# A change to a kernel

A Trainium2 kernel in Tile for eight cores. Each change is traced through the code before it is run; then its result is given, and at the end why.

## The inputs

From the reference program:

~~~python
D_MODEL = 1024
BATCH = 1
SEQ = 2048
DEPTH = 1
N_MIXERS = 4
MIXER_WIDTH = D_MODEL // 4
D_MIX = N_MIXERS * MIXER_WIDTH
SGU_HEADS = 4
SGU_CHUNK = 128
S5_GROUP = 16
S5_GROUPS = MIXER_WIDTH // S5_GROUP
S5_STATE = 64
S5_DT_MIN = 1e-3
S5_DT_MAX = 1e-1
LRU_HEADS = 4
LRU_CONV = 4
LRU_C = 8.0
FOX_HEADS = 4
FOX_HEAD_DIM = MIXER_WIDTH // FOX_HEADS
ATTN_BLOCK = 128
D_FF = 4 * D_MODEL
RMS_EPS = 1e-6
D_IN_PROJ = 8 * MIXER_WIDTH + FOX_HEADS
kernel_name = "hybrid_parallel_heads_sgu_s5_rglru_fox"
_first_inputs = setup_float32
_narrow_inputs = setup_float32
~~~

The reference program's inputs, by name, type and shape, before any split over the cores:

~~~text
x: bfloat16 [1, 2048, 1024]
norm1_g: bfloat16 [1, 1024]
w_in: bfloat16 [1, 1024, 2052]
sgu_norm_g: bfloat16 [1, 256]
sgu_w: bfloat16 [1, 4, 128, 128]
sgu_b: bfloat16 [1, 4, 128]
s5_lambda_re: bfloat16 [1, 16, 64]
s5_lambda_im: bfloat16 [1, 16, 64]
s5_log_dt: bfloat16 [1, 16]
s5_b_re: bfloat16 [1, 16, 64, 16]
s5_b_im: bfloat16 [1, 16, 64, 16]
s5_c_re: bfloat16 [1, 16, 16, 64]
s5_c_im: bfloat16 [1, 16, 16, 64]
s5_d: bfloat16 [1, 256]
s5_glu_w: bfloat16 [1, 256, 256]
s5_glu_b: bfloat16 [1, 256]
lru_conv_w: bfloat16 [1, 4, 256]
lru_conv_b: bfloat16 [1, 256]
lru_wa: bfloat16 [1, 4, 64, 64]
lru_ba: bfloat16 [1, 4, 64]
lru_wx: bfloat16 [1, 4, 64, 64]
lru_bx: bfloat16 [1, 4, 64]
lru_lambda: bfloat16 [1, 256]
fox_fgate_b: bfloat16 [1, 4]
mix_norm_g: bfloat16 [1, 1024]
w_out: bfloat16 [1, 1024, 1024]
norm2_g: bfloat16 [1, 1024]
w_mlp_in: bfloat16 [1, 1024, 4096]
w_mlp_out: bfloat16 [1, 4096, 1024]
final_g: bfloat16 [1024]
~~~

## The kernel

This version passes the check below. Parts that the changes do not touch are left out, as marked.

~~~python
import numpy as np
import ml_dtypes
import concourse.bass as bass
from concourse import mybir
from concourse.libnrt import PhysicalAddress, get_dma_mask_from_physical, logical_to_physical_core_id
BF = mybir.dt.bfloat16
F32 = mybir.dt.float32
AF = mybir.ActivationFunctionType
ALU = mybir.AluOpType
AX = mybir.AxisListType
EIGHT = ("core_a", "core_b", "hbm")
G8 = [list(range(8))]
EPS = 1e-6
NEG = -1.0e30
TWO_PI = 6.2831850
ONE2 = float(np.uint32(0x3F803F80).view(np.float32))
def input_shard_spec():
    return {
        "x": (None, EIGHT, None),
        "s5_lambda_re": (None, EIGHT, None),
        "s5_lambda_im": (None, EIGHT, None),
        "s5_log_dt": (None, EIGHT),
        "s5_b_re": (None, EIGHT, None, None),
        "s5_b_im": (None, EIGHT, None, None),
        "s5_c_re": (None, EIGHT, None, None),
        "s5_c_im": (None, EIGHT, None, None),
        "s5_d": (None, EIGHT),
    }
def _tables():
# ... lines 30 to 41 left out
    for r in range(8):
        a, b = (tri, full) if r // 4 == 0 else (zero, tri)
        masks[r] = np.concatenate([a, b, a.T, b.T], axis=1)
    grid = np.concatenate([np.arange(17), 16 * np.arange(128)]).astype(np.float32)
    grid = np.broadcast_to(grid, (128, 145)).copy()
    return ident, onehot, masks.astype(bf), grid
class Lazy:
    def __init__(self, make, parent=None):
        self.make, self.parent, self.real = make, parent, None
    def get(self):
        if self.real is None:
            self.real = self.make() if self.parent is None else self.make(self.parent.get())
        return self.real
    def __getitem__(self, key):
        return Lazy(lambda t: t[key], self)
    def __getattr__(self, name):
        if name not in ("rearrange", "unsqueeze", "broadcast_to", "bitcast"):
            raise AttributeError(name)
        return lambda *a, **k: Lazy(lambda t: getattr(t, name)(*a, **k), self)
    def root(self):
        return self if self.parent is None else self.parent.root()
def real(x):
    return x.get() if isinstance(x, Lazy) else x
class Pools:
    def __init__(self, pool, rotate):
        self.pool, self.rotate = pool, rotate
    def tile(self, shape, dt, **kw):
        def make():
            if kw.get("bufs", 1) == 2:
                return self.pool.tile(shape, dt, name=kw["name"], tag=self.rotate(kw["tag"]))
            return self.pool.tile(shape, dt, **kw)
        t = Lazy(make)
        t.tag, t.bufs = kw.get("tag"), kw.get("bufs", 1)
        return t
class Step:
    def __init__(self, eng, run, outs, ins, name, func=None):
        self.eng, self.run, self.outs, self.ins, self.name, self.func = eng, run, outs, ins, name, func
        self.result = None
class Steps:
    def __init__(self, warm):
        self.steps, self.warm = [], warm
    def add(self, eng, run, outs=(), ins=(), name="", func=None):
        self.steps.append(Step(eng, run, list(outs), list(ins), name, func))
        return self.steps[-1]
    def issue(self, order):
        before = None
        for i in order if order is not None else range(len(self.steps)):
            if i < 0:
                self.warm(i, i != before)
            else:
                st = self.steps[i]
                st.result = st.run()
            before = i
class Engine:
    def __init__(self, steps, eng, name):
        self._steps, self._eng, self._name = steps, eng, name
    def __getattr__(self, op):
        def call(*a, **k):
            def run():
                return getattr(self._eng, op)(*[real(x) for x in a], **{n: real(x) for n, x in k.items()})
            outs = [x for x in a[:1]] + [k[n] for n in ("accum_out",) if n in k]
            ins_ = [x for x in a[1:]] + [x for n, x in k.items() if n != "accum_out"]
            func = next((str(x) for x in a if isinstance(x, AF)), None)
            return self._steps.add(self._name, run, outs, ins_, op, func)
        return call
ORDER = [
# ... lines 108 to 137 left out
LAST = None
def kernel(tc, ins, outs):
    global LAST
    nc = tc.nc
    V, S, T, P, SY = nc.vector, nc.scalar, nc.tensor, nc.gpsimd, nc.sync
# ... lines 143 to 149 left out
    with es:
# ... lines 151 to 153 left out
        sb = mixs.enter_context(tc.sbuf_pool(name="mix", bufs=1))
# ... lines 155 to 160 left out
        def rotate(tag):
            turn[tag] = 1 - turn.get(tag, 1)
            return "%s%d" % (tag, turn[tag])
        def mm(shape, dt=F32, name="mm"):
            return psM.tile(shape, dt, name=name, tag=rotate("mm"))
        def sm(shape, dt=F32, name="sm"):
            return psS.tile(shape, dt, name=name, tag="sm")
        def st(shape, dt=F32, name="st"):
            return psA.tile(shape, dt, name=name, tag=rotate("st"))
        def pt_(shape, dt=F32, name="pt"):
            return psB.tile(shape, dt, name=name, tag=rotate("pt"))
        def po_(shape, dt=F32, name="po"):
            return psO.tile(shape, dt, name=name, tag="po")
        man = es.enter_context(tc.manual_schedule(engines={mybir.EngineType.PE, mybir.EngineType.DVE, mybir.EngineType.Activation, mybir.EngineType.SP}))
        chain = []
        def dep(later, earlier):
            tc.add_manual_dep(later.ins, earlier.ins.name,
                              mybir.DependencyInfo(mybir.DependencyClass.Sync, mybir.DependencyReason.DATA),
                              reason="pace")
        def paced(out, in_, depth=3, after=None):
            i = SY.dma_start(out, in_)
            if len(chain) >= depth:
                dep(i, chain[-depth])
            if after is not None:
                dep(i, after)
            chain.append(i)
            return i
        def flat(ap):
            return ap.flatten()
        xt = pers.tile([128, 2, 1024], BF, name="xt")
# ... lines 191 to 193 left out
        ident = pers.tile([128, 128], BF, name="ident")
        S.dma_start(ident[:], ident_d[:])
        grow = sb.tile([8, 128], BF, name="grow")
        S.dma_start(grow[:], flat(ins["norm1_g"][:]).rearrange("(r f) -> r f", f=128))
        lre = sb.tile([128, 1], BF, name="lre")
        lim = sb.tile([128, 1], BF, name="lim")
        ldt = sb.tile([128, 1], BF, name="ldt")
        grid = sb.tile([128, 145], F32, name="grid")
        w_in = ins["w_in"][0].rearrange("(k p) n -> p k n", p=128)
        win = winp.tile([128, 8, 2052], BF, name="win")
        for k4 in range(2):
            SY.dma_start(ldt[64 * k4:64 * k4 + 64, :], ins["s5_log_dt"][0:1, k4:k4 + 1].broadcast_to([64, 1]))
            lo, hi = ((1792, 2052), (1536, 1792))[k4]
            paced(win[:, :, lo:hi], w_in[:, :, lo:hi])
            if k4 == 0:
                SY.dma_start(lim[:], flat(ins["s5_lambda_im"][:]).unsqueeze(1))
                SY.dma_start(grid[:], grid_d[:])
        SY.dma_start(lre[:], flat(ins["s5_lambda_re"][:]).unsqueeze(1))
        bfb = sb.tile([128, 4], BF, name="bfb")
        lamc = sb.tile([128, 2], BF, name="lamc")
        braw = sb.tile([128, 2, 16], BF, name="braw")
        craw = sb.tile([32, 2, 2, 64], BF, name="craw")
        drow = sb.tile([32, 1], BF, name="drow")
        oneh = pers.tile([128, 24], F32, name="oneh")
# ... lines 218 to 228 left out
        ]
        for lo, hi in ((1280, 1536), (768, 1024), (512, 768), (1024, 1280), (0, 256), (256, 512)):
            paced(win[:, :, lo:hi], w_in[:, :, lo:hi])
            for _ in range(3):
                if small:
                    SY.dma_start(*small.pop(0))
        NV = 36
        vrow = sb.tile([NV, 128], BF, name="vrow")
# ... lines 237 to 242 left out
        masks = sb.tile([128, 512], BF, name="masks")
        SY.dma_start(masks[:], masks_d[bass.ds(pid, 1), :, :].rearrange("o p f -> (o p) f"))
        wg = sb.tile([128, 2, 2, 128], BF, name="wg")
        P.memset(wg[:], 0.0)
        for j, n in enumerate(("lru_wa", "lru_wx")):
            for hh in range(2):
                SY.dma_start(wg[64 * hh:64 * hh + 64, j, :, 64 * hh:64 * hh + 64],
                             ins[n][0].rearrange("(t e) i j -> e i t j", e=2)[hh])
        sgw = sb.tile([128, 4, 128], BF, name="sgw")
        SY.dma_start(sgw[:], ins["sgu_w"][0].rearrange("h t s -> t h s"))
        sgg = sb.tile([128, 256], BF, name="sgg")
        SY.dma_start(sgg[:], ins["sgu_norm_g"][0:1, :].broadcast_to([128, 256]))
        glw = sb.tile([128, 2, 256], BF, name="glw")
        SY.dma_start(glw[:], ins["s5_glu_w"][0].rearrange("(k p) n -> p k n", p=128))
        glb = sb.tile([1, 256], BF, name="glb")
        SY.dma_start(glb[:], ins["s5_glu_b"][0:1, :])
        onec = pers.tile([128, 1], F32, name="onec")
        V.memset(onec[:], 1.0)
        mhalf = pers.tile([128, 2], F32, name="mhalf")
        V.memset(mhalf[:], -0.5)
        onesb = pers.tile([128, 128], BF, name="onesb")
        V.memset(onesb[:], 1.0)
        triu = sb.tile([128, 128], BF, name="triu")
        P.affine_select(triu[:], onesb[:], [[1, 128]], ALU.is_ge, 0.0, base=0, channel_multiplier=-1)
        kaug = sb.tile([98, 8, 256], BF, name="kaug")
        qaug = sb.tile([98, 8, 128], BF, name="qaug")
        vaug = sb.tile([128, 8, 2, 80], BF, name="vaug")
        ust = sb.tile([128, 2052], BF, name="ust")
        mx = sb.tile([128, 8, 4], F32, name="mx")
        s5s = sb.tile([128, 2, 130], BF, name="s5s")
        P.memset(vaug[:, :, :, 64:65], 1.0)
        gt = sb.tile([128, 16, 32], BF, name="gt")
        ca = sb.tile([128, 2, 17, 32], BF, name="ca")
        wst = sb.tile([128, 2, 16, 32], BF, name="wst")
        bbb = sb.tile([128, 2, 32], BF, name="bbb")
# ... lines 278 to 283 left out
        def warm(kind, new):
            if new:
                wps[kind] = (po_, sm, mm, st, pt_)[-1 - kind]([128, 256], F32, "wps")
            w = real(wps[kind])
            T0.matmul(w[:], lhsT=onesb[:], rhs=onesb[:].unsqueeze(1).broadcast_to([128, 2, 128]), start=True, stop=True)
        steps = Steps(warm)
        LAST = steps
        T0, V0, S0, P0, sb0 = T, V, S, P, sb
        T, V, S, P = (Engine(steps, e, n) for e, n in ((T, "PE"), (V, "DVE"), (S, "ACT"), (P, "POOL")))
        sb = Pools(sb0, rotate)
        def lazy_ps(f, tag, bufs):
            def tile(shape, dt=F32, name=tag):
                t = Lazy(lambda: f(shape, dt, name))
                t.tag, t.bufs = "ps_" + tag, bufs
                return t
            return tile
        ps0 = (mm, sm, st, pt_, po_)
        mm, sm, st, pt_, po_ = (lazy_ps(f, n, c) for f, n, c in ((mm, "mm", 2), (sm, "sm", 1), (st, "st", 2), (pt_, "pt", 2), (po_, "po", 1)))
        def exchange(stream, outs_, sends):
            def run():
                o = [real(x) for x in outs_]
                with tc.collective(replica_groups=G8, shared_outs=o, sems=1, stream=stream) as cc:
                    inc = 0
                    for dst, src, kw in sends:
                        inc += cc.remote_dma_broadcast_einops(real(dst), real(src), remote_sem=cc.sems[0], **kw)
                    cc.wait_inc(cc.sems[0], inc, acquire=o)
            return steps.add("CC", run, list(outs_), [x for _, x, _ in sends], stream)
        junk = pers.tile([128, 1024], BF, name="junk")
        junk2 = sb.tile([128, 256], BF, name="junk2")
        hx = sb.tile([128, 2, 1024], BF, name="hx", tag="hx")
        def rstd(ssn, n, name):
            r = sb.tile([128, n], F32, name=name + "_r")
            V.tensor_scalar(r[:], ssn, EPS, None, ALU.add)
            P.tensor_tensor(r[:], r[:], mhalf[:, 0:n], ALU.pow)
            return r
        def f32copy(src, shape, name):
            t = sb.tile(shape, F32, name=name)
            V.tensor_copy(t[:], src)
            return t
        ss1 = sb.tile([128, 4], F32, name="ss1")
# ... lines 324 to 327 left out
        for b in range(2):
            r = sb.tile([128, 1], F32, name="n1%d_r" % b)
            V.scalar_tensor_tensor(r[:], ss1[:, 2 * b:2 * b + 1], EPS, ss1[:, 2 * b + 1:2 * b + 2], ALU.add, ALU.add)
            P.tensor_tensor(r[:], r[:], mhalf[:, 0:1], ALU.pow)
            r1.append(r)
        r1p = [s for s in steps.steps if s.eng == "POOL"][-1]
        def clear(tile):
            def run():
                i = P0.memset(tile[:], 0.0)
                tc.add_manual_dep(i.ins, r1p.result.ins.name,
                                  mybir.DependencyInfo(mybir.DependencyClass.NoSync, mybir.DependencyReason.DATA), reason="after norm1")
                return i
            steps.add("POOL", run, [tile[:]], [r1[1][:]], "memset")
# ... lines 341 to 343 left out
        dtt = sb.tile([128, 1], F32, name="dtt")
# ... lines 345 to 347 left out
        g1 = sb.tile([128, 8], F32, name="g1")
        V.tensor_copy(g1[:], pg1[:])
        thp = sb.tile([128, 1], F32, name="thp")
        V.tensor_scalar(thp[:], limf[:], dtt[:], 1.0 / (2.0 * np.pi), ALU.mult, ALU.mult)
        tph = sb.tile([128, 2, 145], F32, name="tph")
# ... lines 353 to 355 left out
        rnd = sb.tile([128, 2, 145], F32, name="rnd")
        MAGIC = 12582912.0
# ... lines 358 to 361 left out
        sc = sb.tile([128, 2, 145], F32, name="sc")
        S.activation(sc[:], tph[:], AF.Sin, scale=TWO_PI)
        hT = sb.tile([128, 8, 256], BF, name="hT")
        for b in range(2):
            for half in range(2):
                pt = (st if half == 0 else pt_)([128, 4, 128], BF, name="pt")
                for k in range(4):
                    kk = half * 4 + k
                    T.transpose(pt[:, k, :], hx[:, b, kk * 128:kk * 128 + 128], ident[:])
                if half == 0:
                    g = g1[:, half * 4:half * 4 + 4].unsqueeze(2).broadcast_to([128, 4, 128])
                    V.tensor_tensor(hT[:, half * 4:half * 4 + 4, b * 128:b * 128 + 128], pt[:], g, ALU.mult)
                else:
                    for k in range(4):
                        kk = half * 4 + k
                        S.mul(hT[:, kk, 128 * b:128 * b + 128], pt[:, k, :], g1[:, kk:kk + 1])
        lref = f32copy(lre[:], [128, 1], "lref")
        xdt = sb.tile([128, 1], F32, name="xdt")
        V.tensor_tensor(xdt[:], lref[:], dtt[:], ALU.mult)
        magt = sb.tile([128, 17], F32, name="magt")
        S.activation(magt[:], grid[:, 0:17], AF.Exp, scale=xdt[:])
        den = sb.tile([128, 1], F32, name="den")
# ... lines 384 to 388 left out
        fyl = sb.tile([128, 10], F32, name="fyl")
        V.tensor_copy(fyl[:, 8:10], lamc[:])
        fy = fyl[:, 0:8].rearrange("p (b h) -> p b h", b=2)
        src_k = sb.tile([64, 2, 4, 256], BF, name="src_k")
        src_q = sb.tile([64, 2, 4, 128], BF, name="src_q")
        src_v = sb.tile([128, 2, 4, 2, 64], BF, name="src_v")
        def proj(lo):
            pk = mm([128, 256], name="pk")
            for k in range(8):
                T.matmul(pk[:], lhsT=win[:, k, lo:lo + 128], rhs=hT[:, k, :], start=k == 0, stop=k == 7)
            return pk
        def do_k(t):
            pk = proj(1536 + 128 * t)
            for hh in range(2):
                half = pk[64 * hh:64 * hh + 64, :]
                if t == 0:
                    S.copy(src_k[:, :, hh, :], half.unsqueeze(1).broadcast_to([64, 2, 256]))
                else:
                    V.tensor_copy(src_k[:, 0, 2 + hh, :], half)
            if t == 1:
                V.tensor_copy(src_k[:, 1, 2:4, :], src_k[:, 0, 2:4, :])
        def do_v(b):
            pvv = mm([128, 260], name="pvv")
            for k in range(8):
                T.matmul(pvv[:], lhsT=hT[:, k, 128 * b:128 * b + 128], rhs=win[:, k, 1792:2052], start=k == 0, stop=k == 7)
            V.tensor_tensor(fy[:, b, :], pvv[:, 256:260], bfb[:], ALU.add)
            pv4 = pvv[:, 0:256].rearrange("p (h c) -> p h c", h=4)
            V.tensor_copy(src_v[:, 0, :, b, :], pv4)
            return pv4
        def do_q(t):
            pq = proj(1280 + 128 * t)
            for hh in range(2):
                src = pq[64 * hh:64 * hh + 64, :].rearrange("p (b f) -> p b f", b=2)
                if t == 1:
                    V.tensor_scalar(src_q[:, :, 2 * t + hh, :], src, 0.125, None, ALU.mult)
                else:
                    S.mul(src_q[:, :, 2 * t + hh, :], src, 0.125)
        pvA = do_v(0)
        pvB = do_v(1)
        fa = sb.tile([128, 10], F32, name="fa")
        V.scalar_tensor_tensor(fa[:], fyl[:], -1.0, fyl[:], ALU.mult, ALU.max)
        fm = sb.tile([128, 10], F32, name="fm")
        V.tensor_scalar(fm[:], fyl[:], -1.0, 0.0, ALU.mult, ALU.max)
        fe = sb.tile([128, 10], F32, name="fe")
        S.activation(fe[:], fa[:], AF.Exp, scale=-1.0)
        fl = sb.tile([128, 10], F32, name="fl")
# ... lines 435 to 439 left out
        ar = sb.tile([128, 17], F32, name="ar")
        ai = sb.tile([128, 17], F32, name="ai")
# ... lines 442 to 444 left out
        fspl = sb.tile([128, 10], F32, name="fspl")
        V.tensor_tensor(fspl[:], fm[:], fl[:], ALU.add)
        fp3 = sb.tile([128, 3, 8], BF, name="fp3")
        frem = sb.tile([128, 2, 8], F32, name="frem")
# ... lines 449 to 457 left out
        pcum = po_([128, 2, 8], name="pcum")
        for c, w in enumerate((triu, onesb)):
            for j in range(3):
                T.matmul(pcum[:, c, :], lhsT=w[:], rhs=fp3[:, j, :], start=j == 0, stop=j == 2)
        fcum = sb.tile([128, 16], F32, name="fcum")
        ftot = sb.tile([128, 4], F32, name="ftot")
# ... lines 464 to 466 left out
        fall = sb.tile([128, 8, 4], F32, name="fall")
# ... lines 468 to 470 left out
        nre = sb.tile([128, 1], F32, name="nre")
        V.tensor_scalar(nre[:], ar[:, 1:2], -1.0, None, ALU.add)
        fac = sb.tile([128, 4], F32, name="fac")
# ... lines 474 to 478 left out
        bb = sb.tile([128, 2, 16], F32, name="bb")
        btmp = sb.tile([128, 2, 16], F32, name="btmp")
# ... lines 481 to 484 left out
        def halves():
            for g in range(2):
                yield slice(64 * g, 64 * g + 64), slice(16 * g, 16 * g + 16)
        def cmul(dst, base, n, negate_im, E, tname):
            t = [sb.tile([128, 17, 16], F32, name="cm%d" % j, tag=tname[j]) for j in range(4)]
# ... lines 490 to 496 left out
            E.tensor_tensor(t[3][:, 0:n, :], aib, bre, ALU.mult)
            for pp, cs in halves():
                E.tensor_tensor(dst[pp, 0, 0:n, cs], t[0][pp, 0:n, :], t[1][pp, 0:n, :], ALU.subtract)
                if negate_im:
                    V.scalar_tensor_tensor(dst[pp, 1, 0:n, cs], t[2][pp, 0:n, :], -1.0, t[3][pp, 0:n, :], ALU.mult, ALU.subtract)
                else:
                    E.tensor_tensor(dst[pp, 1, 0:n, cs], t[2][pp, 0:n, :], t[3][pp, 0:n, :], ALU.add)
        cmul(wst, bb, 16, False, P, ("tau", "ix", "la", "ti"))
        cz = sb.tile([128, 2, 16], F32, name="cz")
        for pp, cs in halves():
            V.tensor_copy(cz[pp], pct[pp, :, cs])
        do_q(0)
        cmul(ca, cz, 17, True, V, ("ca0", "ca1", "ca2", "ca3"))
        fmask = sb.tile([128, 8, 4], F32, name="fmask")
        foff = sb.tile([128, 4], F32, name="foff")
        V.tensor_tensor(fmask[:], fall[:], oneh[:, 8:16].unsqueeze(2).broadcast_to([128, 8, 4]), ALU.mult)
        V.tensor_reduce(foff[:], fmask[:].rearrange("p r h -> p h r"), AX.X, ALU.add)
        ncc = sb.tile([128, 2, 4], F32, name="ncc")
        V.tensor_tensor(ncc[:], fcum[:, 0:8].rearrange("p (b h) -> p b h", b=2), foff[:].unsqueeze(1).broadcast_to([128, 2, 4]), ALU.add)
        c3 = sb.tile([128, 2, 2, 4, 3], BF, name="c3")
        rem1 = sb.tile([128, 2, 4], F32, name="rem1")
        rem2 = sb.tile([128, 2, 4], F32, name="rem2")
        def dup(t):
            return t[:].unsqueeze(2).broadcast_to([128, 2, 2, 4])
# ... lines 521 to 525 left out
        do_q(1)
        for pp, cs in halves():
            V.tensor_copy(bbb[pp, :, cs], bb[pp])
        cx = sb.tile([128, 2, 260], BF, name="cx")
        hsrc = sb.tile([128, 2, 4], BF, name="hsrc")
# ... lines 531 to 534 left out
        hall = sb.tile([128, 8, 2, 4], BF, name="hall")
# ... lines 536 to 538 left out
        src_c = sb.tile([24, 256], BF, name="src_c")
# ... lines 540 to 549 left out
        src_u = sb.tile([32, 8, 256], BF, name="src_u")
        for t in range(2):
            pu = proj(512 + 128 * t)
            for s_ in range(4):
                if t == 1:
                    V.tensor_copy(src_u[:, 4 * t + s_, :], pu[32 * s_:32 * s_ + 32, :])
                else:
                    S.copy(src_u[:, 4 * t + s_, :], pu[32 * s_:32 * s_ + 32, :])
        exchange("u", [ust[:]], [(ust[32 * q:32 * q + 32, q:q + 2048], src_u[:], dict(rearrange="R a S f -> S a (R f)")) for q in range(4)])
        pv = po_([128, NV], BF, name="pv")
        T.transpose(pv[:], vrow[:], ident[0:NV, 0:NV])
        vt = pers.tile([128, NV], F32, name="vt")
        V.tensor_copy(vt[:], pv[:])
        wT = sb.tile([128, 2, 4, 128], BF, name="wT")
        for c in range(2):
            pw = (sm if c == 0 else po_)([128, 4, 128], BF, name="pw")
            for m in range(4):
                T.transpose(pw[:, m, :], wst[:, c, 12 - 4 * m:16 - 4 * m, :].rearrange("p a b -> p (a b)"), ident[:])
            S.copy(wT[:, c], pw[:])
        drf = f32copy(drow[:], [32, 1], "drf")
        ddiag = sb.tile([32, 32], BF, name="ddiag")
# ... lines 571 to 575 left out
        gtm = sb.tile([32, 16, 32], BF, name="gtm")
# ... lines 577 to 579 left out
        rho = sb.tile([128, 128], F32, name="rho")
        V.tensor_copy(rho[:], magt[:, 16:17].broadcast_to([128, 128]))
        sp2 = sb.tile([128, 4], F32, name="sp2")
        V.tensor_scalar(sp2[:, 0:2], fspl[:, 8:10], 2.0, None, ALU.mult)
        V.tensor_scalar(sp2[:, 2:4], fspl[:, 8:10], -4.0, None, ALU.mult)
        hb = sb.tile([128, 4], F32, name="hb")
        V.tensor_scalar(hb[:], vt[:, BA:BA + 4], 0.5, None, ALU.mult)
        cdiag = sb.tile([128, 4, 2, 128], BF, name="cdiag")
# ... lines 588 to 591 left out
        src_o = sb.tile([128, 8, 64], BF, name="src_o")
        gate = []
        def s_chunk(i, c0):
            tot = (2 * i + 2) * 128
            cw = min(512, tot - c0)
            ps = st([128, 512], name="ps")
            last = c0 + cw == tot
            T.matmul(ps[:, 0:cw], lhsT=qaug[0:67, i, :], rhs=kf[0:67, c0:c0 + cw], start=True, stop=not last)
            if last:
                T.matmul(ps[:, cw - 256:cw], lhsT=ident[:], rhs=masks[:, 0:256], start=False, stop=True)
            gate.append(V.tensor_reduce(mx[:, i, c0 // 512:c0 // 512 + 1], ps[:, 0:cw], AX.X, ALU.max, negate=True))
        chunks = [(i, c0) for i in range(8) for c0 in range(0, (2 * i + 2) * 128, 512)]
        s_next = iter(chunks)
        def s_steps(n):
            for _ in range(n):
                s_chunk(*next(s_next))
        def attn_shift(i0, n):
            nm = sb.tile([128, n], F32, name="nm%d" % i0)
            V.tensor_reduce(nm[:], mx[:, i0:i0 + n, :], AX.X, ALU.min)
            mh = sb.tile([128, n, 2], BF, name="mh%d" % i0)
            V.tensor_copy(mh[:, :, 0], nm[:])
            V.tensor_tensor(mh[:, :, 1], nm[:], mh[:, :, 0], ALU.subtract)
            return mh
        def attn_shift2(i0, n, mh):
            pm = sm([2, n, 128], BF, name="pm")
            for j in range(n):
                T.transpose(pm[:, j, :], mh[:, j, :], ident[:])
            V.tensor_copy(qaug[96:98, i0:i0 + n, :], pm[:])
        pTs = {}
        def p_st(i, c0):
            nk = 2 * i + 2
            if c0 == 0:
                pTs[i] = sb.tile([128, 16, 128], BF, name="pT", tag="pT", bufs=2)
            cn = min(4, nk - c0)
            ps = pt_([128, 512], name="pst")
            for j in range(c0, c0 + cn):
                last = j >= nk - 2
                o = ps[:, (j - c0) * 128:(j - c0) * 128 + 128]
                T.matmul(o, lhsT=kf[0:98, j * 128:j * 128 + 128], rhs=qaug[0:98, i, :], start=True, stop=not last)
                if last:
                    mc = 256 + 128 * (j - nk + 2)
                    T.matmul(o, lhsT=ident[:], rhs=masks[:, mc:mc + 128], start=False, stop=True)
            S.activation(pTs[i][:, c0:c0 + cn, :], ps[:, 0:cn * 128].rearrange("p (j f) -> p j f", f=128), AF.Exp)
        def p_pv(po, g, i, c0):
            nk = 2 * i + 2
            for j in range(c0, min(c0 + 4, nk)):
                T.matmul(po[:, g, :], lhsT=pTs[i][:, j, :], rhs=vaug[:, j // 2, j % 2, 0:65], start=j == 0, stop=j == nk - 1)
        def attn_p(i0, n):
            po = po_([128, 4, 65], name="po")
            for g in range(n):
                for c0 in range(0, 2 * (i0 + g) + 2, 4):
                    p_st(i0 + g, c0)
                    p_pv(po, g, i0 + g, c0)
            rs = sb.tile([128, n], F32, name="rs%d" % i0)
            V.reciprocal(rs[:], po[:, 0:n, 64])
            V.tensor_tensor(src_o[:, i0:i0 + n, :], po[:, 0:n, 0:64], rs[:].unsqueeze(2).broadcast_to([128, n, 64]), ALU.mult)
        ynT = pers.tile([128, 8, 256], BF, name="ynT")
        gg = sb.tile([128, 2, 256], BF, name="gg")
        ga = sb.tile([128, 2, 512], BF, name="ga")
        def do_gate(t):
            pc = proj(1024 + 128 * t)
            S.activation(gg[:, t, :], pc[:], AF.Gelu_apprx_tanh)
        def do_a(b):
            pa = mm([128, 512], name="pa")
            for k in range(8):
                T.matmul(pa[:], lhsT=hT[:, k, 128 * b:128 * b + 128], rhs=win[:, k, 0:512], start=k == 0, stop=k == 7)
                if k in (3, 7):
                    s_steps(1)
            S.activation(ga[:, b, :], pa[:], AF.Gelu_apprx_tanh)
# ... lines 661 to 663 left out
        hm = sb.tile([128, 8, 8], F32, name="hm")
        ohp = oneh[:, 0:8].unsqueeze(2).broadcast_to([128, 8, 8])
        V.tensor_tensor(hm[:], hall[:].rearrange("p r t f -> p r (t f)"), ohp, ALU.mult)
        hsel = sb.tile([128, 8], F32, name="hsel")
        V.tensor_reduce(hsel[:], hm[:].rearrange("p r f -> p f r"), AX.X, ALU.add)
        V.tensor_copy(cx[:, :, 0:4], hsel[:].rearrange("p (t f) -> p t f", t=2))
        xc = sb.tile([128, 2, 256], BF, name="xc")
# ... lines 671 to 675 left out
        tr_ = sb.tile([128, 2, 256], F32, name="tr_", tag="L0")
        trs = sb.tile([128, 2], F32, name="trs")
        ti_ = sb.tile([128, 2, 256], F32, name="ti_", tag="ti")
        tau = sb.tile([128, 2, 256], F32, name="tau", tag="tau")
        la = sb.tile([128, 2, 256], F32, name="la", tag="la")
        lsum = sb.tile([128, 2, 2], F32, name="lsum")
# ... lines 682 to 689 left out
        vv = sb.tile([128, 2, 128], F32, name="vv", tag="ca3")
# ... lines 691 to 695 left out
        rt = sb.tile([128, 2, 128], F32, name="rt", tag="ca0")
        t5 = sb.tile([128, 2, 128], F32, name="t5", tag="ca1")
# ... lines 698 to 703 left out
        rs5 = sb.tile([128, 2, 128], F32, name="rs5", tag="ca2")
# ... lines 705 to 719 left out
        ysrc = sb.tile([128, 512], BF, name="ysrc")
        S.activation(ysrc[:], pY[:].rearrange("p i c -> p (i c)"), AF.Gelu_apprx_tanh)
        yrec = sb.tile([128, 2, 8, 32], BF, name="yrec")
# ... lines 723 to 727 left out
        sq = sb.tile([128, 2, 256], F32, name="sq", tag="sq")
# ... lines 729 to 731 left out
        trt = sb.tile([128, 2], F32, name="trt")
        V.scalar_tensor_tensor(trt[:], trs[:], 256.0, sp2[:, 2:4], ALU.add, ALU.mult)
        S.activation(lsum[:, 0, :], trt[:], AF.Exp)
        ix = sb.tile([128, 2, 256], F32, name="ix", tag="ix")
# ... lines 736 to 739 left out
        lh = sb.tile([128, 2, 256], F32, name="lh", tag="tau")
        lb = ti_
        def lru_b():
            P.tensor_tensor(ix[:], sq[:], ix[:], ALU.mult)
            V.scalar_tensor_tensor(lb[:], la[:], 1.0, ix[:], ALU.add, ALU.mult)
        def lru_scan():
            for t in range(2):
                V.tensor_tensor_scan(lh[:, t, :], la[:, t, :], lb[:, t, :], 0.0, ALU.mult, ALU.add)
                V.tensor_copy(lsum[:, 1, t:t + 1], lh[:, t, 255:256])
        lall = sb.tile([128, 8, 4], F32, name="lall")
        def lru_send():
            exchange("lru", [lall[:]], [
                (lall[:], lsum[:].rearrange("p a b -> p (a b)"), dict(repeat="R p f -> S p R f")),
            ])
        wo = pers.tile([128, 8, 1024], BF, name="wo")
        wm1 = [pers.tile([128, 8, 2048], BF, name="wm1a")]
        w1 = ins["w_mlp_in"][0].rearrange("(k p) n -> p k n", p=128)
        fgb = pers.tile([128, 1024], BF, name="fgb")
        wm1S = ExitStack()
        def load_wm1(half):
            for cg in range(8 * half, 8 * half + 8):
                lo = 256 * (cg % 8)
                for k4 in range(2):
                    paced(wm1[half][:, 4 * k4:4 * k4 + 4, lo:lo + 256], w1[:, 4 * k4:4 * k4 + 4, 256 * cg:256 * cg + 256], depth=2 + half)
        def load_a():
            w_out = ins["w_out"][0].rearrange("(k p) n -> p k n", p=128)
            for k2 in range(4):
                paced(wo[:, 2 * k2:2 * k2 + 2, :], w_out[:, 2 * k2:2 * k2 + 2, :], depth=2, after=gate[0].result if k2 == 0 else None)
            load_wm1(0)
        def load_b():
            winS.close()
            wm1p = wm1S.enter_context(tc.sbuf_pool(name="wm1p", bufs=1, side="right", reuse_waits="tile"))
            wm1.append(wm1p.tile([128, 8, 2048], BF, name="wm1b"))
            load_wm1(1)
            SY.dma_start(fgb[:], ins["final_g"][:].unsqueeze(0).broadcast_to([128, 1024]))
        steps.add("SP", load_a, [wo[:]], [mx[:, 0, 0:1]], "load_a")
        steps.add("SP", load_b, [win[:, :, :]], [wo[:]], "load_b")
# ... lines 777 to 785 left out
        sgT = sb.tile([128, 4, 128], BF, name="sgT")
        S.copy(sgT[:], psg[:])
        P.affine_select(sgT[:], sgT[:], [[0, 4], [1, 128]], ALU.is_ge, 0.0, base=0, channel_multiplier=-1)
        ssv = sb.tile([128, 2], F32, name="ssv")
# ... lines 790 to 793 left out
        vn = sb.tile([128, 4, 2, 64], BF, name="vn")
        ya = sb.tile([128, 2, 256], BF, name="ya")
        def sgu_v():
            for b in range(2):
                v_ = ga[:, b, 256:512]
                P.tensor_scalar(v_, v_, rv[:, b:b + 1], 0.0, ALU.mult, ALU.add)
                P.tensor_tensor(vn[:, :, b, :], v_.rearrange("p (h c) -> p h c", h=4), sgg[:].rearrange("p (h c) -> p h c", h=4), ALU.mult)
        def sgu_mix():
            px = mm([128, 4, 2, 64], name="px")
            for h in range(4):
                T.matmul(px[:, h], lhsT=sgT[:, h, :], rhs=vn[:, h, :, :], start=True, stop=True)
            for h in range(4):
                V.scalar_tensor_tensor(ya[:, :, 64 * h:64 * h + 64], px[:, h], vt[:, SGB + h:SGB + 1 + h], ga[:, :, 64 * h:64 * h + 64], ALU.add, ALU.mult)
        gst = {}
        def group_ss(y, name, amp=1.0):
            ss = sb.tile([128, 2], F32, name=name + "_ss")
            for b in range(2):
                S.activation(junk[:, 0:256], y[:, b, :], AF.Square, scale=amp / 16, accum_out=ss[:, b:b + 1])
            gst[name] = rstd(ss[:], 2, name)
        def group_out(y, cblk, name, amp=1.0, perm=False):
            r = gst[name]
            yb = sb.tile([128, 2, 256], BF, name=name + "_yb", tag="g_yb")
            for b in range(2):
                V.tensor_scalar(yb[:, b, :], y[:, b, :], r[:, b:b + 1], amp, ALU.mult, ALU.mult)
            pt = sm([128, 2, 2, 128], BF, name=name + "_pt")
            for b in range(2):
                for t in range(2):
                    T.transpose(pt[:, t, b, :], yb[:, b, 128 * t:128 * t + 128], ident[:])
            for t in range(2):
                g = vt[:, MG + cblk + t:MG + 1 + cblk + t]
                if perm:
                    S.mul(ynT[:, cblk + t, :].rearrange("p (a b i) -> p b a i", b=2, i=16), pt[:, t].rearrange("p b (a i) -> p b a i", i=16), g)
                else:
                    S.mul(ynT[:, cblk + t, :], pt[:, t].rearrange("p b f -> p (b f)"), g)
        lend = sb.tile([128, 2, 8], F32, name="lend")
        lpk = sb.tile([128, 2, 8], F32, name="lpk")
        hin = sb.tile([128, 2], F32, name="hin")
        yc = sb.tile([128, 2, 256], F32, name="yc", tag="L0")
        ycb = sb.tile([128, 2, 256], BF, name="ycb")
        s2 = sb.tile([128, 2, 256], BF, name="s2")
        ssc = sb.tile([128, 2], F32, name="ssc")
        rcb = sb.tile([128, 2, 2], BF, name="rcb")
        def lru_fin():
            for t in range(2):
                V.tensor_tensor_scan(lend[:, t, :], lall[:, :, t], lall[:, :, 2 + t], 0.0, ALU.mult, ALU.add)
            for t in range(2):
                V.scalar_tensor_tensor(lpk[:, t, :], lend[:, t, :], 1.0, oneh[:, 0:8], ALU.mult, ALU.mult, accum_out=hin[:, t:t + 1])
            for t in range(2):
                V.tensor_tensor_scan(yc[:, t, :], la[:, t, :], lb[:, t, :], hin[:, t:t + 1], ALU.mult, ALU.add)
            P.tensor_tensor(ycb[:], yc[:], gg[:], ALU.mult)
            S.activation(s2[:], ycb[:], AF.Square, scale=1.0 / 16)
        def lru_norm():
            pss = sm([128, 2], name="pss")
            for b in range(2):
                for t in range(2):
                    T.matmul(pss[:, b:b + 1], lhsT=s2[:, t, 128 * b:128 * b + 128], rhs=onesb[:, 0:1], start=t == 0, stop=t == 1)
            gst["rc"] = rstd(pss[:], 2, "rc")
        def lru_norm2():
            rc = gst["rc"]
            V.tensor_copy(rcb[:, 0, :], rc[:])
            V.tensor_tensor(rcb[:, 1, :], rc[:], rcb[:, 0, :], ALU.subtract)
            pR = sm([128, 256], name="pR")
            for b in range(2):
                for j in range(2):
                    T.matmul(pR[:, 128 * b:128 * b + 128], lhsT=rcb[:, j, b:b + 1].broadcast_to([128, 128]), rhs=ident[:], start=j == 0, stop=j == 1)
            for t in range(2):
                V.scalar_tensor_tensor(ynT[:, 4 + t, :], ycb[:, t, :], vt[:, MG + 4 + t:MG + 5 + t], pR[:], ALU.mult, ALU.mult)
        yrf = yrec[:].rearrange("p b r c -> p b (r c)")
        ybT = sb.tile([128, 2, 2, 128], BF, name="ybT")
        yg = sb.tile([128, 2, 256], F32, name="yg", tag="tau")
        tg = sb.tile([128, 2, 256], F32, name="tg", tag="ix")
        def glu1():
            pyt = sm([128, 2, 2, 128], BF, name="pyt")
            for b in range(2):
                for t in range(2):
                    T.transpose(pyt[:, b, t, :], yrf[:, b, 128 * t:128 * t + 128], ident[:])
            S.copy(ybT[:], pyt[:])
        def glu2():
            pgl = mm([128, 2, 256], name="pgl")
            for b in range(2):
                for t in range(2):
                    T.matmul(pgl[:, b, :], lhsT=ybT[:, b, t, :], rhs=glw[:, t, :], start=t == 0, stop=False)
                T.matmul(pgl[:, b, :], lhsT=onesb[0:1, :], rhs=glb[:], start=False, stop=True)
            S.activation(tg[:], pgl[:], AF.Tanh, scale=0.5)
        def glu3():
            P.tensor_scalar(tg[:], tg[:], 1.0, 1.0, ALU.add, ALU.mult)
            P.tensor_tensor(yg[:], tg[:], yrf, ALU.mult)
            group_ss(yg, "gb_", 0.5)
        sgu_v()
        sgu_mix()
        group_ss(ya, "ga_")
        attn_p(4, 2)
        lru_fin()
        lru_norm()
        glu1()
        lru_norm2()
        glu2()
        group_out(ya, 0, "ga_")
        glu3()
        attn_p(6, 2)
        yd = sb.tile([128, 2, 256], BF, name="yd")
        exchange("yd", [yd[:]], [
            (yd[:].rearrange("p b (h c) -> p (b h) c", h=4), src_o[:], dict(rearrange="R p S f -> S p R f")),
        ])
        group_out(yg, 2, "gb_", amp=0.5, perm=True)
        x2f = pers.tile([128, 2, 1024], F32, name="x2f")
        x2b = sb.tile([128, 2, 1024], BF, name="x2b", tag="hx")
        h2T = pers.tile([128, 8, 256], BF, name="h2T")
        pws = {}
        for b in range(2):
            for n in range(2):
                pw = (st if b == 0 else pt_)([128, 512], name="pwo")
                cs = slice(512 * n, 512 * n + 512)
                if n == 1:
                    T.matmul(pw[:], lhsT=ident[:], rhs=xt[:, b, cs], start=True, stop=False)
                for k in range(6):
                    T.matmul(pw[:], lhsT=ynT[:, k, 128 * b:128 * b + 128], rhs=wo[:, k, cs], start=n == 0 and k == 0, stop=False)
                pws[b, n] = pw
        ssd = sb.tile([128, 2], F32, name="ssd")
        S.activation(junk[:, 0:256], yd[:, 0, :], AF.Square, scale=1.0 / 16, accum_out=ssd[:, 0:1])
        V.scalar_tensor_tensor(junk2[:], yd[:, 1, :], 1.0 / 256, yd[:, 1, :], ALU.mult, ALU.mult, accum_out=ssd[:, 1:2])
        rd = rstd(ssd[:], 2, "rd")
        ydn = sb.tile([128, 2, 256], BF, name="ydn")
        for b in range(2):
            V.tensor_scalar(ydn[:, b, :], yd[:, b, :], rd[:, b:b + 1], None, ALU.mult)
        for b in range(2):
            pdt = (sm if b == 0 else mm)([128, 2, 128], BF, name="pdt")
            for t in range(2):
                T.transpose(pdt[:, t, :], ydn[:, b, 128 * t:128 * t + 128], ident[:])
            for t in range(2):
                g = vt[:, MG + 6 + t:MG + 7 + t]
                if b == 1:
                    V.tensor_scalar(ynT[:, 6 + t, 128 * b:128 * b + 128], pdt[:, t], g, None, ALU.mult)
                else:
                    S.mul(ynT[:, 6 + t, 128 * b:128 * b + 128], pdt[:, t], g)
        for b in range(2):
            for n in range(2):
                pw = pws[b, n]
                cs = slice(512 * n, 512 * n + 512)
                for k in range(6, 8):
                    T.matmul(pw[:], lhsT=ynT[:, k, 128 * b:128 * b + 128], rhs=wo[:, k, cs], start=False, stop=k == 7)
                if n == 0:
                    V.tensor_tensor(x2b[:, b, cs], pw[:], xt[:, b, cs], ALU.add)
                else:
                    S.copy(x2b[:, b, cs], pw[:])
        for b in range(2):
            for n in range(2):
                pt = (mm if n == 0 else po_)([128, 4, 128], BF, name="pt2")
                for k in range(4):
                    kk = n * 4 + k
                    T.transpose(pt[:, k, :], x2b[:, b, kk * 128:kk * 128 + 128], ident[:])
                if n == 0:
                    g = vt[:, N2:N2 + 4].unsqueeze(2).broadcast_to([128, 4, 128])
                    V.tensor_tensor(h2T[:, 0:4, b * 128:b * 128 + 128], pt[:], g, ALU.mult)
                else:
                    for k in range(4, 8):
                        S.mul(h2T[:, k, b * 128:b * 128 + 128], pt[:, k - 4, :], vt[:, N2 + k:N2 + k + 1])
        for b in range(2):
            for n in range(2):
                cs = slice(512 * n, 512 * n + 512)
                if n == 0:
                    V.tensor_tensor(x2f[:, b, cs], pws[b, n][:], xt[:, b, cs], ALU.add)
                else:
                    V.tensor_copy(x2f[:, b, cs], pws[b, n][:])
        phs = []
        for m in range(4):
            ph = (sm, mm, mm, po_)[m]([128, 256], name="ph")
            phs.append(ph)
        for k4 in range(2):
            for m in range(4):
                for k in range(4 * k4, 4 * k4 + 4):
                    T.matmul(phs[m][:], lhsT=wm1[0][:, k, 128 * m:128 * m + 128], rhs=h2T[:, k, :], start=k == 0, stop=k == 7)
        steps.issue(ORDER)
        T, V, S, P = T0, V0, S0, P0
        mm, sm, st, pt_, po_ = ps0
        mixs.close()
        late = es.enter_context(tc.sbuf_pool(name="late", bufs=1, reuse_waits="tile"))
        w2 = ins["w_mlp_out"][0].rearrange("(k p) n -> p k n", p=128)
        w2t = []
        for m in range(32):
            wt = late.tile([128, 1024], BF, name="wt%d" % m)
            w2t.append(wt)
        sb = late
        ss2 = sb.tile([128, 2], F32, name="ss2")
        rsq = sb.tile([128, 2], F32, name="rsq")
        hid = sb.tile([128, 32, 256], BF, name="hid")
        for m in range(32):
            paced(w2t[m][:], w2[:, m, :])
        for m in range(32):
            ph = real(phs[m]) if m < 4 else (st if m < 6 else pt_ if m < 8 else mm)([128, 256], name="ph")
            for k in range(8 if m >= 4 else 0):
                T.matmul(ph[:], lhsT=wm1[m // 16][:, k, 128 * (m % 16):128 * (m % 16) + 128], rhs=h2T[:, k, :], start=k == 0, stop=k == 7)
            rl = sb.tile([128, 256], BF, name="rl", bufs=6)
            S.activation(rl[:], ph[:], AF.Relu)
            V.tensor_tensor(hid[:, m, :], rl[:], rl[:], ALU.mult)
            if m in (8, 10):
                b = (m - 8) // 2
                S.activation(junk[:], x2f[:, b, :], AF.Square, scale=1.0 / 32, accum_out=ss2[:, b:b + 1])
            if m == 12:
                V.tensor_scalar(rsq[:], ss2[:], EPS, None, ALU.add)
                V.reciprocal(rsq[:], rsq[:])
        wm1S.close()
        gatp = es.enter_context(tc.sbuf_pool(name="gatp", bufs=1, side="right", reuse_waits="tile"))
        gats = [gatp.tile([128, 7, 1024], BF, name="gat%d" % b) for b in range(2)]
        out_v = outs[0][0].rearrange("(r b p) d -> b p r d", p=128, b=2)
        def to_first(arm):
            rank = arm.logical % 8
            phys = [logical_to_physical_core_id(arm.logical - rank + r, arm.node_id_4, trn_type="TRN2") for r in range(8)]
            first = PhysicalAddress.from_phys(phys[0], node_id=arm.node_id_4)
            ways = [get_dma_mask_from_physical(p, phys[0]) for p in phys]
            incs = sum(bin(w).count("1") for w in ways[1:])
            return rank, dict(pid=first.pnc, routing_id=first.rid, dma_engine_mask=ways[rank]), incs
        PO, SP_, DV = mybir.EngineType.Pool, mybir.EngineType.SP, mybir.EngineType.DVE
        osbs = [sb.tile([128, 1024], BF, name="osb%d" % b) for b in range(2)]
        x3gs = [sb.tile([128, 1024], BF, name="x3g%d" % b) for b in range(2)]
        r3s = [sb.tile([128, 1], F32, name="r3%d" % b) for b in range(2)]
        r3all = gatp.tile([128, 7, 1], F32, name="r3all")
        parts = [[(0, 512), (512, 1024)], [(0, 512), (512, 896), (896, 1024)]]
        with tc.collective(replica_groups=G8, shared_outs=[gats[0][:], gats[1][:], r3all[:]], sems=5, stream="out") as cc:
            for b in range(2):
                x3g, r3 = x3gs[b], r3s[b]
                ss3 = sb.tile([128, 3], F32, name="ss3%d" % b)
                last = len(parts[b]) - 1
                for n, (lo, hi) in enumerate(parts[b]):
                    cs = slice(lo, hi)
                    pm0 = st([128, 512], name="pm0")
                    for m in range(32):
                        T.matmul(pm0[:, 0:hi - lo], lhsT=hid[:, m, 128 * b:128 * b + 128], rhs=w2t[m][:, cs], start=m == 0, stop=m == 31)
                    x3 = sb.tile([128, 512], F32, name="x3", tag="x3", bufs=2)
                    V.scalar_tensor_tensor(x3[:, 0:hi - lo], pm0[:, 0:hi - lo], rsq[:, b:b + 1], x2f[:, b, cs], ALU.mult, ALU.add)
                    S.activation(junk[:, 0:hi - lo], x3[:, 0:hi - lo], AF.Square, scale=1.0 / 32, accum_out=ss3[:, n:n + 1])
                    if n == 0:
                        V.tensor_scalar(ss3[:, 0:1], ss3[:, 0:1], EPS, None, ALU.add)
                    elif n < last:
                        V.tensor_tensor(ss3[:, 0:1], ss3[:, 0:1], ss3[:, n:n + 1], ALU.add)
                    V.tensor_tensor(x3g[:, cs], x3[:, 0:hi - lo], fgb[:, cs], ALU.mult)
                    if b == 1:
                        for arm in tc.SwitchCoreId([PO]):
                            rank, way, _ = to_first(arm)
                            if rank > 0:
                                cc.remote_dma(gats[1][:, rank - 1, cs], x3g[:, cs], remote_sem=cc.sems[1 + n], **way)
                P.tensor_tensor(r3[:], ss3[:, 0:1], ss3[:, last:last + 1], ALU.add)
                P.tensor_tensor(r3[:], r3[:], mhalf[:, 0:1], ALU.pow)
                if b == 0:
                    V.tensor_scalar(osbs[0][:], x3g[:], r3[:], None, ALU.mult)
                    for arm in tc.SwitchCoreId([PO, SP_]):
                        rank, way, incs = to_first(arm)
                        if rank > 0:
                            cc.remote_dma(gats[0][:, rank - 1, :], osbs[0][:], remote_sem=cc.sems[0], **way)
                        else:
                            cc.wait_entry_barrier(synchronizes=[gats[0][:]])
                            SY.dma_start(out_v[0][:, 0, :], osbs[0][:])
                            cc.wait_inc(cc.sems[0], incs, acquire=[gats[0][:]])
                            SY.dma_start(out_v[0][:, 1:8, :], gats[0][:])
                else:
                    for arm in tc.SwitchCoreId([PO, SP_, DV]):
                        rank, way, incs = to_first(arm)
                        if rank > 0:
                            cc.remote_dma(r3all[:, rank - 1, :], r3[:], remote_sem=cc.sems[4], **way)
                        else:
                            V.tensor_scalar(osbs[1][:], x3g[:], r3[:], None, ALU.mult)
                            SY.dma_start(out_v[1][:, 0, :], osbs[1][:])
                            for n, (lo, hi) in enumerate(parts[1]):
                                cc.wait_inc(cc.sems[1 + n], incs, acquire=[gats[1][:, :, lo:hi]])
                            cc.wait_inc(cc.sems[4], incs, acquire=[r3all[:]])
                            for r in range(7):
                                V.tensor_scalar(gats[1][:, r, :], gats[1][:, r, :], r3all[:, r, :], None, ALU.mult)
                                SY.dma_start(out_v[1][:, 1 + r, :], gats[1][:, r, :])
~~~

## The check

Each version is built for the chip and then run in the instruction-level simulator with its race detector on. The run must end, and the outputs must be finite and agree with the reference within bounds. A version can fail by a data race, a semaphore race, a deadlock, NaN or inf, wrong values, a read of memory that it has not written, or a refusal by the build. The simulator fills memory that was never written with NaN and refuses most reads of bytes that still belong to an earlier tile. Tile gives a tile its slot at its first write; tiles of one tag take their slots in the order in which the code first writes them, while other ready work may be reordered; a deadlock over slots is found when the kernel is built. The race detector takes semaphore waits and drains, with what follows from them, as order. Queue order serves between TensorE's matmuls and transposes, except in the row-tile case below; on another engine it does not order a compute instruction's write after an earlier compute instruction's read, whatever the distance. It also counts as data races, when nothing orders them, two engines on one PSUM bank and 32-partition quadrant, reads included; two matmuls from different row tiles of one tiling mode into one bank and quadrant; and two Pool instructions in which different Q7 cores both read or both write the same 16 partitions, the cores being counted from each operand's start partition. A wait on an engine's compute instruction covers its earlier compute instructions. Most reads of SBUF or PSUM bytes last written under another tensor's name are refused, padding included.

## Change 1, to the kernel above

~~~diff
--- before.py
+++ after.py
@@ -1005,13 +1005,15 @@
             return rank, dict(pid=first.pnc, routing_id=first.rid, dma_engine_mask=ways[rank]), incs
         PO, SP_, DV = mybir.EngineType.Pool, mybir.EngineType.SP, mybir.EngineType.DVE
         osbs = [sb.tile([128, 1024], BF, name="osb%d" % b) for b in range(2)]
-        x3gs = [sb.tile([128, 1024], BF, name="x3g%d" % b) for b in range(2)]
-        r3s = [sb.tile([128, 1], F32, name="r3%d" % b) for b in range(2)]
-        r3all = gatp.tile([128, 7, 1], F32, name="r3all")
+        x3gs = [sb.tile([128, 1024], BF, name="x3g0"), sb.tile([128, 896], BF, name="x3g1")]
+        x3c = sb.tile([128, 64 + 1], F32, name="x3c")
+        gatc = gatp.tile([128, 7, 64 + 1], F32, name="gatc")
+        r30 = sb.tile([128, 1], F32, name="r30")
         parts = [[(0, 512), (512, 1024)], [(0, 512), (512, 896), (896, 1024)]]
-        with tc.collective(replica_groups=G8, shared_outs=[gats[0][:], gats[1][:], r3all[:]], sems=5, stream="out") as cc:
+        with tc.collective(replica_groups=G8, shared_outs=[gats[0][:], gats[1][:], gatc[:]], sems=3, stream="out") as cc:
             for b in range(2):
-                x3g, r3 = x3gs[b], r3s[b]
+                x3g = x3gs[b]
+                r3 = r30[:] if b == 0 else x3c[:, 64:64 + 1]
                 ss3 = sb.tile([128, 3], F32, name="ss3%d" % b)
                 last = len(parts[b]) - 1
                 for n, (lo, hi) in enumerate(parts[b]):
@@ -1026,16 +1028,17 @@
                         V.tensor_scalar(ss3[:, 0:1], ss3[:, 0:1], EPS, None, ALU.add)
                     elif n < last:
                         V.tensor_tensor(ss3[:, 0:1], ss3[:, 0:1], ss3[:, n:n + 1], ALU.add)
-                    V.tensor_tensor(x3g[:, cs], x3[:, 0:hi - lo], fgb[:, cs], ALU.mult)
-                    if b == 1:
+                    dst = x3c[:, 0:64].bitcast(BF) if b == 1 and n == last else x3g[:, cs]
+                    V.tensor_tensor(dst, x3[:, 0:hi - lo], fgb[:, cs], ALU.mult)
+                    if b == 1 and n == last - 1:
                         for arm in tc.SwitchCoreId([PO]):
                             rank, way, _ = to_first(arm)
                             if rank > 0:
-                                cc.remote_dma(gats[1][:, rank - 1, cs], x3g[:, cs], remote_sem=cc.sems[1 + n], **way)
-                P.tensor_tensor(r3[:], ss3[:, 0:1], ss3[:, last:last + 1], ALU.add)
-                P.tensor_tensor(r3[:], r3[:], mhalf[:, 0:1], ALU.pow)
+                                cc.remote_dma(gats[1][:, rank - 1, 0:896], x3g[:], remote_sem=cc.sems[1], **way)
+                P.tensor_tensor(r3, ss3[:, 0:1], ss3[:, last:last + 1], ALU.add)
+                P.tensor_tensor(r3, r3, mhalf[:, 0:1], ALU.pow)
                 if b == 0:
-                    V.tensor_scalar(osbs[0][:], x3g[:], r3[:], None, ALU.mult)
+                    V.tensor_scalar(osbs[0][:], x3g[:], r3, None, ALU.mult)
                     for arm in tc.SwitchCoreId([PO, SP_]):
                         rank, way, incs = to_first(arm)
                         if rank > 0:
@@ -1049,13 +1052,15 @@
                     for arm in tc.SwitchCoreId([PO, SP_, DV]):
                         rank, way, incs = to_first(arm)
                         if rank > 0:
-                            cc.remote_dma(r3all[:, rank - 1, :], r3[:], remote_sem=cc.sems[4], **way)
+                            cc.remote_dma(gatc[:, rank - 1, :], x3c[:], remote_sem=cc.sems[2], **way)
                         else:
-                            V.tensor_scalar(osbs[1][:], x3g[:], r3[:], None, ALU.mult)
+                            V.tensor_scalar(osbs[1][:, 0:896], x3g[:], r3, None, ALU.mult)
+                            V.tensor_scalar(osbs[1][:, 896:1024], x3c[:, 0:64].bitcast(BF), r3, None, ALU.mult)
                             SY.dma_start(out_v[1][:, 0, :], osbs[1][:])
-                            for n, (lo, hi) in enumerate(parts[1]):
-                                cc.wait_inc(cc.sems[1 + n], incs, acquire=[gats[1][:, :, lo:hi]])
-                            cc.wait_inc(cc.sems[4], incs, acquire=[r3all[:]])
+                            cc.wait_inc(cc.sems[1], incs, acquire=[gats[1][:, :, 0:896]])
+                            cc.wait_inc(cc.sems[2], incs, acquire=[gatc[:]])
                             for r in range(7):
-                                V.tensor_scalar(gats[1][:, r, :], gats[1][:, r, :], r3all[:, r, :], None, ALU.mult)
+                                f = gatc[:, r, 64:64 + 1]
+                                V.tensor_scalar(gats[1][:, r, 0:896], gats[1][:, r, 0:896], f, None, ALU.mult)
+                                V.tensor_scalar(gats[1][:, r, 896:1024], gatc[:, r, 0:64].bitcast(BF), f, None, ALU.mult)
                                 SY.dma_start(out_v[1][:, 1 + r, :], gats[1][:, r, :])
~~~

### Trace

1. Hunks in the diff's order.
   - Hunk 1: `x3gs[1]` shrinks from [128,1024] to [128,896] BF. `x3c` [128,65] F32 and `r30` [128,1] F32 replace the two `r3` tiles. `gatc` [128,7,65] F32 replaces `r3all`. `sems` goes from 5 to 3, `shared_outs` names `gatc`, and `r3` becomes an AP (`r30[:]` or `x3c[:, 64:65]`).
   - Hunk 2: the last part of b=1 is written through `x3c[:, 0:64].bitcast(BF)`. One send at n=1 replaces three sends. The Pool add and pow use the AP `r3`.
   - Hunk 3: the late send carries `x3c` into `gatc` on `sems[2]`. Rank 0 scales `osbs[1]` in two pieces, waits on `sems[1]` and `sems[2]`, and scales each gathered row in two pieces, the second from `gatc` into `gats[1][:, r, 896:1024]`.

2. Is every byte of the new sources written before it is read?
   - For b=0, `last` is 1. `dst` is `x3g[:, cs]` for (0,512) and (512,1024), so `x3g0` is full as before.
   - For b=1, `last` is 2. n=0 writes `x3g1[:, 0:512]` and n=1 writes `x3g1[:, 512:896]`. At n=1 the condition `n == last - 1` holds, and `x3g[:]` is exactly those 896 columns.
   - n=2 has lo=896 and hi=1024. `dst` is 64 F32 words seen as 128 BF elements, against `x3[:, 0:128]` and `fgb[:, 896:1024]`, so the shapes are [128,128] on all three. No trip indexes `x3g1` at 896 or above.
   - Pool then writes word 64. The 260 bytes of each `x3c` row are 256 from DVE plus 4 from Pool, and the send follows both in the code. This closes with full coverage.

3. Are the bitcast views legal?
   - In `x3c` the row step is 65 words, or 130 BF elements. The BF view starts at byte 0 and the scalar at byte 256, a multiple of 4.
   - In `gatc`, row r starts at byte 260·r: 0 for r=0, 780 for r=3, 1560 for r=6. All are multiples of 4 and of 2. The scalar sits at 260·r+256, also a multiple of 4. The Trainium skill's SBUF page asks only for a start at a multiple of the element size.
   - The views keep dim 0 as the partition and step 1 inside the row, so no operand leaves its row. The name behind the bytes stays `x3c` or `gatc`, so the rule about another tensor's name is not touched.

4. Could two BF values read as an F32 word be NaN? The remote copy is F32 to F32, with no cast between `x3c` and `gatc`. An F32 word has an all-ones exponent only if its high BF half has one, that is, only if that BF value is already inf or NaN. Finite values give finite words, and readers return to BF through `gatc[:, r, 0:64].bitcast(BF)`. No NaN arises here.

5. Semaphore counts.
   - `sems[0]` is untouched: one send per rank 1..7 for b=0, waited with `incs`.
   - `sems[1]` gets one send per rank, the n=1 send, and is waited once with `incs`.
   - `sems[2]` gets one send per rank, the `x3c` send, and is waited once with `incs`. Indices 0, 1 and 2 fit `sems=3`.
   - The old waits on `sems[1..3]` and `sems[4]` vanish with the sends that fed them. No semaphore carries two sends in flight from one rank, so an intermediate count cannot meet the wait early.
   - `incs` counts mask bits and not bytes. The earlier code used the same `incs` for a [128,512] and a [128,1] transfer, so the sizes [128,896] and [128,65] do not enter it.

6. Is the late send ordered after both writers of `x3c`? DVE writes columns 0:64 outside the arm. Pool writes column 64 with `P.tensor_tensor(r3, r3, mhalf[:, 0:1], ALU.pow)`. The send in the arm reads `x3c[:]`, a read-after-write on both, and Tile places the waits from access history. Nothing writes `x3c` or `x3g1` afterwards, so no write can follow a remote read. DVE and Pool write different bytes of the row, so they do not conflict.

7. The Pool pair on `r3`. The add reads `ss3` columns 0 and 2 for b=1; `ss3[:, 1:2]` was folded into column 0 at n=1. The pow works in place. Operands start at partition 0, so each Q7 core stays on its own 16 partitions, and neither operand is in PSUM. This is legal.

8. Who writes `gats[1][:, r, 896:1024]` on rank 0?
   - No remote write reaches those columns now; the send names `gats[1][:, rank - 1, 0:896]`. The first writer is `V.tensor_scalar(gats[1][:, r, 896:1024], ...)`, and `out_v[1][:, 1 + r, :]` then reads all 1024 columns: 896 scaled in place plus these 128. All bytes are written under the name `gats1` before the read.
   - Is that local write ordered, given that the waits acquire only columns 0:896? Remote writers touch other bytes, so no cross-core pair overlaps. The former owner is `wm1b`, read by TensorE for m=16..31. Each such matmul feeds `hid`, `hid` feeds `pm0`, and `pm0` feeds `x3` on DVE before this point, so those reads are complete.
   - Would the builder object to a local write into a part of `shared_outs` that no `acquire` names? No printed line states such a rule, and the Trainium skill does not say. Ranks 1..7 never acquire any of `gats[1]`, so leaving a part unacquired is not refused in itself. This stays the least certain place.

9. DVE neighbours on rank 0. For each r, the two `tensor_scalar` instructions write columns 0:896 and 896:1024, which are disjoint. The first reads its own output range element for element, with the same start and step, so port 1 does not overtake port 0. The second reads `gatc` and writes `gats1`. The scalar `f` comes from `gatc`, acquired on `sems[2]` before the loop, and is [128,1] F32. Both `osbs[1]` pieces together cover 0:1024 before `out_v[1][:, 0, :]`. All starts are at partition 0, so no quadrant mismatch arises.

10. Space. `gatp` holds 2·14336 + 1820 = 30492 bytes, padded 30496. `wm1b`, just closed on the same side, held 32768. In `late`, with 32-byte padding, the old set is 2048+32+32 = 2112 bytes and the new set is 1792+288+32 = 2112. There is no growth in `late`.

11. Values. The last 128 columns are rounded to BF before the final scale, exactly as `x3g` rounded them, and the factor stays F32. The row for rank r+1 uses `gatc` row r, matching `gatc[:, rank - 1, :]`. Numbers are unchanged.

12. Blocking. Pool on ranks 1..7 issues the n=1 send, then the add, the pow and the late send; none waits on rank 0's later work. Rank 0's waits on `sems[1]` and `sems[2]` depend only on those sends. No cycle appears.

13. Weighing. No trip leaves a byte unwritten, a count unmet or a pair of accesses unordered. The riskiest new access is the DVE write to `gats[1][:, r, 896:1024]` outside any acquired region. It closes because the send's destination `gats[1][:, rank - 1, 0:896]` excludes it and the chain through `hid` and `pm0` orders the old readers. The forecast is a pass, with the remaining doubt on the builder's treatment of that unacquired region.

Verdict before the run: it passes the check (chance of passing: 83 in 100).

### Result

The version passed the check.

## Why change 1 passed

A near version produced NaN or inf:

~~~text
concourse.bass_interp.WorkerFailure: Worker process crashed during simulation: 4 (exit code 1)
Worker 4 raised bass_rust.NonfiniteError: x3c_1842 has 1 nan elements, 0.006009615384615385%
~~~

From that version to this one:

~~~diff
--- before.py
+++ after.py
@@ -1007,6 +1007,6 @@
         osbs = [sb.tile([128, 1024], BF, name="osb%d" % b) for b in range(2)]
         x3gs = [sb.tile([128, 1024], BF, name="x3g0"), sb.tile([128, 896], BF, name="x3g1")]
-        x3c = sb.tile([128, 1024 - 896 + 2], BF, name="x3c")
-        gatc = gatp.tile([128, 7, 1024 - 896 + 2], BF, name="gatc")
+        x3c = sb.tile([128, 64 + 1], F32, name="x3c")
+        gatc = gatp.tile([128, 7, 64 + 1], F32, name="gatc")
         r30 = sb.tile([128, 1], F32, name="r30")
         parts = [[(0, 512), (512, 1024)], [(0, 512), (512, 896), (896, 1024)]]
@@ -1014,5 +1014,5 @@
             for b in range(2):
                 x3g = x3gs[b]
-                r3 = r30[:] if b == 0 else x3c[:, 1024 - 896:1024 - 896 + 2].bitcast(F32)
+                r3 = r30[:] if b == 0 else x3c[:, 64:64 + 1]
                 ss3 = sb.tile([128, 3], F32, name="ss3%d" % b)
                 last = len(parts[b]) - 1
@@ -1029,5 +1029,5 @@
                     elif n < last:
                         V.tensor_tensor(ss3[:, 0:1], ss3[:, 0:1], ss3[:, n:n + 1], ALU.add)
-                    dst = x3c[:, 0:1024 - 896] if b == 1 and n == last else x3g[:, cs]
+                    dst = x3c[:, 0:64].bitcast(BF) if b == 1 and n == last else x3g[:, cs]
                     V.tensor_tensor(dst, x3[:, 0:hi - lo], fgb[:, cs], ALU.mult)
                     if b == 1 and n == last - 1:
@@ -1056,11 +1056,11 @@
                         else:
                             V.tensor_scalar(osbs[1][:, 0:896], x3g[:], r3, None, ALU.mult)
-                            V.tensor_scalar(osbs[1][:, 896:1024], x3c[:, 0:1024 - 896], r3, None, ALU.mult)
+                            V.tensor_scalar(osbs[1][:, 896:1024], x3c[:, 0:64].bitcast(BF), r3, None, ALU.mult)
                             SY.dma_start(out_v[1][:, 0, :], osbs[1][:])
                             cc.wait_inc(cc.sems[1], incs, acquire=[gats[1][:, :, 0:896]])
                             cc.wait_inc(cc.sems[2], incs, acquire=[gatc[:]])
                             for r in range(7):
-                                f = gatc[:, r, 1024 - 896:1024 - 896 + 2].bitcast(F32)
+                                f = gatc[:, r, 64:64 + 1]
                                 V.tensor_scalar(gats[1][:, r, 0:896], gats[1][:, r, 0:896], f, None, ALU.mult)
-                                V.tensor_scalar(gats[1][:, r, 896:1024], gatc[:, r, 0:1024 - 896], f, None, ALU.mult)
+                                V.tensor_scalar(gats[1][:, r, 896:1024], gatc[:, r, 0:64].bitcast(BF), f, None, ALU.mult)
                                 SY.dma_start(out_v[1][:, 1 + r, :], gats[1][:, r, :])
~~~

The riskiest point is one tile carrying two dtypes: 128 BF values and the F32 factor `r3`. The kept version declares `x3c` as `[128, 64 + 1], F32`, so Pool's factor in `x3c[:, 64:64 + 1]` is a native F32 word. The BF values enter through `x3c[:, 0:64].bitcast(BF)`. Read as F32, such a pair takes its sign and exponent from the high BF half, so finite BF values always make finite words.

The near version declared 130 BF elements and wrote the factor through `.bitcast(F32)` over the last two. The low half of an F32 is mantissa bits only. Read as a BF value, it is NaN when its bits 14 to 7 are all ones and the seven below are not all zero. The message fits: 0.006009615 % is 1 in 16640, and 128 × 130 = 16640, so the simulator counted `x3c` at its declared BF dtype and found one bad element. The kept version holds the same bytes and passes with finite outputs, so the 128 BF values and the F32 factor are finite, which leaves that low half in one partition. The message names no instruction.

The finiteness test follows the dtype of the view through which an instruction or a DMA reads; the late send reads `x3c[:]` with no bitcast, so there it is the declared dtype. Both layouts hold the same bytes, and the near version's readers view the factor as F32, so on a chip the near version would likely be harmless (not run).

The trace in hindsight. The forecast was right. Step 4 decided it: "only if its high BF half has one" is the property the F32 declaration relies on, though the step asked it only of the 64 packed words and not of the opposite layout. One name is wrong: the tile that steps 8 and 9 call `gats1` is named `gat1` by `name="gat%d" % b`. Recounted: 260-byte rows, 780 and 1560 for r=3 and r=6, 1792 + 288 + 32 = 2112 and 2048 + 32 + 32 = 2112, 30496 in `gatp` under 32768, three semaphores with one send per rank each. The pass settles, for the simulator and the build, step 8's open doubt about the unacquired columns 896:1024 of `gats[1]`, which the step itself left to unseen builder behaviour.

To carry over. When a change packs BF values and an F32 scalar into one tile, check through which dtype each instruction or DMA reads it (the declared one where the read takes no bitcast) and read every word of that view at that dtype: pairs of finite BF values are finite as F32, but the low half of an F32 can be NaN as BF.
